# A change to a kernel

A Trainium2 kernel in Tile. Each change is traced through the code before it is run; then its result is given, and at the end why.

## The inputs

From the reference program:

~~~python
D_MODEL = 1024
BATCH = 1
SEQ = 1024
DEPTH = 2
N_MIXERS = 2
N_MLSTM_LAYERS = (DEPTH + 1) // 2
N_CONV_LAYERS = DEPTH // 2
MLSTM_INNER = 2 * D_MODEL
MLSTM_HEADS = 4
MLSTM_HEAD_DIM = MLSTM_INNER // MLSTM_HEADS
QKV_BLOCK = 4
MLSTM_CONV = 4
CHUNK = 64
CONF_KERNEL = 31
D_FF = 2816
FFN_CONV = 3
EPS = 1e-6
kernel_name = "hybrid_mlstm_conformer_convffn_adaln"
_first_inputs = setup_inputs
_narrow_inputs = setup_inputs
~~~

The reference program's inputs, by name, type and shape:

~~~text
x: float32 [1, 1024, 1024]
c: float32 [1, 1024]
ada_w: float32 [2, 1024, 6144]
ada_b: float32 [2, 6144]
norm_mix_g: float32 [2, 1024]
norm_ffn_g: float32 [2, 1024]
final_g: float32 [1024]
mlstm_w_up: float32 [1, 1024, 4096]
mlstm_conv_w: float32 [1, 4, 2048]
mlstm_conv_b: float32 [1, 2048]
mlstm_wq: float32 [1, 512, 4, 4]
mlstm_wk: float32 [1, 512, 4, 4]
mlstm_wv: float32 [1, 512, 4, 4]
mlstm_w_if: float32 [1, 6144, 8]
mlstm_b_if: float32 [1, 8]
mlstm_ln_w: float32 [1, 2048]
mlstm_skip: float32 [1, 2048]
mlstm_w_down: float32 [1, 2048, 1024]
conf_w_pw1: float32 [1, 1024, 2048]
conf_b_pw1: float32 [1, 2048]
conf_dw_w: float32 [1, 31, 1024]
conf_dw_b: float32 [1, 1024]
conf_ln_g: float32 [1, 1024]
conf_ln_b: float32 [1, 1024]
conf_w_pw2: float32 [1, 1024, 1024]
conf_b_pw2: float32 [1, 1024]
ffn_w_up: float32 [2, 1024, 5632]
ffn_conv_w: float32 [2, 3, 5632]
ffn_conv_b: float32 [2, 5632]
ffn_w_down: float32 [2, 2816, 1024]
~~~

## The kernel

This version passes the check below. Parts that the changes do not touch are left out, as marked.

~~~python
from contextlib import ExitStack
from itertools import chain
import concourse.bass as bass
import concourse.tile as tile
from concourse import mybir
from concourse._compat import with_exitstack
F32 = mybir.dt.float32
F32R = mybir.dt.float32r
AF = mybir.ActivationFunctionType
ALU = mybir.AluOpType
PSUM = bass.MemoryType.PSUM
DRAM = bass.MemoryType.DRAM
P = 128
D = 1024
S = 1024
DEPTH = 2
KB = D // P
HS = 512
NHALF = S // HS
INNER = 2048
IB = INNER // P
HEADS = 4
CB = IB // HEADS
DH = INNER // HEADS
NJ = S // P
FF = 2816
FB = FF // P
MK = 4
CK = 31
FK = 3
EPS = 1e-6
BIG = 1.0e30
GUARD_MAX = 1.0e17
PAR = {}
# ... lines 35 to 58 left out
NPAR = _n
CON = {}
# ... lines 61 to 64 left out
NCON = _n
ON_PE = (1, 3, 5, 7)
@with_exitstack
def trunk(ctx, tc, a):
    nc = tc.nc
    v, sc, gp, pe = nc.vector, nc.scalar, nc.gpsimd, nc.tensor
    dma = nc.sync.dma_start
    main = ctx.enter_context(tc.tile_pool(name="main", bufs=1))
    hpool = ctx.enter_context(tc.tile_pool(name="hpool", bufs=16))
    wpool = ctx.enter_context(tc.tile_pool(name="wpool", bufs=3))
    tpool = ctx.enter_context(tc.tile_pool(name="tpool", bufs=4))
    psum = ctx.enter_context(tc.tile_pool(name="psum", bufs=8, space=PSUM))
    dpool = ctx.enter_context(tc.tile_pool(name="dpool", bufs=1, space=DRAM))
    def phase(name, bufs=1, side=None):
        return tc.tile_pool(name=name, bufs=bufs, side=side, reuse_waits="tile")
    uid = [0]
    def nm(s):
        uid[0] += 1
        return f"{s}_{uid[0]}"
    def ps(shape=(P, HS)):
        return psum.tile(list(shape), F32, tag="ps", name=nm("ps"), padded_shape=[P, HS])
    def t512(dt=F32, tag="t512"):
        return tpool.tile([P, HS], dt, tag=tag, name=nm(tag))
    par = main.tile([P, NPAR], F32, name="par")
    dma(par, a["par"])
    con = main.tile([P, NCON], F32, name="con")
    dma(con, a["con"])
    def pv(name, *idx):
        o, w = PAR[name]
        i = 0
        dims = {
            "ada_b": (DEPTH, 48),
            "gmix": (DEPTH, KB),
            "gffn": (DEPTH, KB),
            "mcw": (MK, IB),
            "fcw": (DEPTH, FK, 2 * FB),
            "fcb": (DEPTH, 2 * FB),
            "dww": (CK, KB),
        }.get(name, (w,))
        for n, k in zip(dims, idx):
            i = i * n + k
        left = 1
        for n in dims[len(idx):]:
            left *= n
            i *= n
        return par[:, o + i : o + i + left]
    def cv(name):
        o, w = CON[name]
        return con[:, o : o + w]
    ones = main.tile([P, P], F32, name="ones")
    gp.memset(ones, 1.0)
    epst = main.tile([P, 1], F32, name="epst")
    gp.memset(epst, EPS)
    ident = cv("ident")
    x_ = []
    mod = main.tile([P, DEPTH, 48], F32, name="mod")
    sclA = main.tile([P, DEPTH, 2, KB], F32, name="sclA")
    ada_ = []
    def raw_tile():
        return wpool.tile([P, 1024], F32, tag="raw", name=nm("raw"))
    def ada_block(layer, b):
        crep, pool = ada_
        w = pool.tile([P, D], F32, tag="ada", name=nm("ada"), bufs=3)
        dma(w, a["ada"][layer, b])
        v.scalar_tensor_tensor(w, w, 1.0, crep, ALU.mult, ALU.mult, accum_out=mod[:, layer, b : b + 1])
        v.tensor_tensor(mod[:, layer, b : b + 1], mod[:, layer, b : b + 1], pv("ada_b", layer, b), ALU.add)
    def scale_of(layer, which, k0, k1):
        g = pv("gmix" if which == 0 else "gffn", layer)
        b = 24 * which + 8
        v.scalar_tensor_tensor(
            sclA[:, layer, which, k0:k1], mod[:, layer, b + k0 : b + k1], 1.0, g[:, k0:k1], ALU.add, ALU.mult
        )
    def ada_part(layer, part):
        for k in range(KB):
            ada_block(layer, 8 * part + k)
        if part in (1, 4):
            scale_of(layer, part // 3, 0, KB)
    def split(raw, out_hi, out_lo):
        sc.copy(out_hi, raw)
        v.tensor_tensor(out_lo, raw, out_hi.bitcast(F32), ALU.subtract)
    def load_weight(src, tag="wu", pool=wpool, bufs=3):
        r = raw_tile()
        dma(r, src)
        w = pool.tile([P, 2, 1024], F32R, tag=tag, name=nm(tag), bufs=bufs)
        split(r, w[:, 0], w[:, 1])
        return w
    PASS = ((0, 0), (0, 1), (1, 0))
    def proj_k(o, w, acts, k, nk):
        for n, (i, j) in enumerate(PASS):
            pe.matmul(
                o,
                w[:, i, k * P : (k + 1) * P],
                acts[k][:, j, :],
                start=k == 0 and n == 0,
                stop=k == nk - 1 and n == 2,
            )
    def proj(w, acts):
        o = ps()
        for k in range(len(acts)):
            proj_k(o, w, acts, k, len(acts))
        return o
    def rms_scale(x, h, on_pe=False):
        c0 = h * HS
        o = ps()
        if on_pe:
            for k in range(KB):
                s = t512()
                sc.activation(s, x[:, k, c0 : c0 + HS], AF.Square)
                pe.matmul(o, ones, s, start=k == 0, stop=k == KB - 1)
        else:
            acc = t512()
            sc.activation(acc, x[:, 0, c0 : c0 + HS], AF.Square)
            for k in range(1, KB):
                s = t512()
                sc.activation(s, x[:, k, c0 : c0 + HS], AF.Square)
                v.tensor_tensor(acc, acc, s, ALU.add)
            pe.matmul(o, ones, acc, start=True, stop=True)
        r = t512()
        sc.activation(r, o, AF.Sqrt, scale=1.0 / D, bias=epst)
        v.reciprocal(r, r)
        return r
    def htile():
        return hpool.tile([P, 2, HS], F32R, tag="h", name=nm("h"))
    class Norm:
        def __init__(self, x, layer, which, first=None):
            self.args = x, layer, which, first
            self.acts = [None] * NHALF
        def half(self, h):
            if self.acts[h] is not None:
                return self.acts[h]
            x, layer, which, first = self.args
            self.acts[h] = [htile() for _ in range(KB)]
            c0 = h * HS
            r = rms_scale(x, h, on_pe=first is not None)
            for k in range(KB):
                if first is not None and h == 0:
                    first(k)
                A = sclA[:, layer, which, k : k + 1]
                sh = mod[:, layer, 24 * which + k : 24 * which + k + 1]
                t = t512()
                v.scalar_tensor_tensor(t, x[:, k, c0 : c0 + HS], A, r, ALU.mult, ALU.mult)
                hl = self.acts[h][k]
                sc.activation(hl[:, 0], t, AF.Identity, bias=sh)
                v.scalar_tensor_tensor(hl[:, 1], t, sh, hl[:, 0].bitcast(F32), ALU.add, ALU.subtract)
            return self.acts[h]
    def up_stream(srcs, half, lead=3, ws=()):
        ws = dict(enumerate(ws))
        def load(i):
            if i < len(srcs) and i not in ws:
                ws[i] = load_weight(srcs[i])
        for i in range(lead):
            load(i)
        got = []
        for h in range(NHALF):
            acts = half(h)
            os = [ps() for _ in range(lead)]
            for k in range(KB):
                for i in range(lead):
                    proj_k(os[i], ws[i], acts, k, KB)
            got += [(i, h, o) for i, o in enumerate(os)]
        yield from got
        for i in range(lead, len(srcs)):
            load(i)
            load(i + 1)
            for h in range(NHALF):
                yield i, h, proj(ws[i], half(h))
    def conv_tile(pool, nk):
        u = pool.tile([P, nk - 1 + S], F32, tag="u", name=nm("u"), bufs=3)
        gp.memset(u[:, : nk - 1], 0.0)
        return u
    def causal_conv(pool, u, o, h, taps, bias, nk, bufs):
        c0 = h * HS
        sc.copy(u[:, nk - 1 + c0 : nk - 1 + c0 + HS], o)
        c = pool.tile([P, HS], F32, tag="c", name=nm("c"), bufs=bufs)
        sc.activation(c, o, AF.Identity, scale=taps[nk - 1], bias=bias)
        for i in range(nk - 2, -1, -1):
            v.scalar_tensor_tensor(c, u[:, i + c0 : i + c0 + HS], taps[i], c, ALU.mult, ALU.add)
        return c
    def residual(o, gate, m, c0):
        xs = x_[0][:, m, c0 : c0 + HS]
        v.scalar_tensor_tensor(xs, o, gate, xs, ALU.mult, ALU.add)
    def down_one(ws, ins, layer, part, m, h):
        o = ps()
        n, last = 0, 3 * len(ws) - 1
        for w, p in zip(ws, ins):
            for i, j in PASS:
                pe.matmul(o, w[:, i, m * P : (m + 1) * P], p[:, j, :], start=n == 0, stop=n == last)
                n += 1
        residual(o, mod[:, layer, 8 * part + m : 8 * part + m + 1], m, h * HS)
    def down_half(ws, ins, layer, part, h):
        for m in range(KB):
            down_one(ws, ins, layer, part, m, h)
    def ffn(layer, normed, following):
        with phase(nm("ffn"), 2) as fp:
            u, c, p = {}, {}, {}
            carry = fp.tile([P, 4, FK - 1], F32, name=nm("carry"), bufs=1)
            def conv_half(b, h, o):
                taps = [pv("fcw", layer, t, b) for t in range(FK)]
                c[b, h] = causal_conv(fp, u[b], o, h, taps, pv("fcb", layer, b), FK, 4)
                j = b % FB
                if (j, h) in c and (FB + j, h) in c:
                    g, val = c.pop((j, h)), c.pop((FB + j, h))
                    sc.activation(g, g, AF.Silu)
                    v.tensor_tensor(val, g, val, ALU.mult)
                    p[j, h] = fp.tile([P, 2, HS], F32R, tag="p", name=nm("p"), bufs=6)
                    split(val, p[j, h][:, 0], p[j, h][:, 1])
            def downs(js):
                return [load_weight(a["fdown"][layer, j], "wd", fp, 2) for j in js]
            def flush(j):
                ws = downs((j, j + 1))
                for m in range(KB):
                    for h in range(NHALF):
                        down_one(ws, [p[j, h], p[j + 1, h]], layer, 5, m, h)
            order = [b for j in range(FB) for b in (j, FB + j)]
            cut = 2 * (FB - 2)
            for i, h, o in up_stream([a["fup"][layer, b] for b in order[:cut]], normed.half):
                b = order[i]
                if h == 0:
                    u[b] = conv_tile(fp, FK)
                conv_half(b, h, o)
                if h == NHALF - 1 and b >= FB and b % 2 == FB % 2 and b > FB:
                    flush(b - FB - 2)
            tail = (FB - 4, FB - 2)
            for h in range(NHALF):
                for i, b in enumerate(order[cut:]):
                    o = proj(load_weight(a["fup"][layer, b]), normed.half(h))
                    if h and i == 0:
                        following()
                    u[b] = conv_tile(fp, FK)
                    edge = u[b][:, HS : HS + FK - 1]
                    if h:
                        gp.tensor_copy(edge, carry[:, i])
                    conv_half(b, h, o)
                    if not h:
                        gp.tensor_copy(carry[:, i], edge)
                for j in tail:
                    down_half(downs((j, j + 1)), [p[j, h], p[j + 1, h]], layer, 5, h)
    def mlstm(normed, keep, k1, es1, es_x0):
        xc_d = [dpool.tile([P, S], F32, name=f"xc_d{j}") for j in range(IB)]
        sz_d = [dpool.tile([P, S], F32, name=f"sz_d{j}") for j in range(IB)]
        hn_d = [dpool.tile([P, S], F32, name=f"hn_d{j}") for j in range(IB)]
        v_d = [dpool.tile([NJ, P, DH], F32, name=f"v_d{h}") for h in range(HEADS)]
        rows_d = dpool.tile([2, HEADS, S], F32, name="rows_d")
        if True:
            m4 = keep.tile([P, 2, IB, 4], F32, name="m4")
            biases = keep.tile([P, HEADS, NJ, NJ], F32, name="biases")
            vmean = keep.tile([P, HEADS, NJ], F32, name="vmean")
            mask4 = cv("mask4")
            g2 = k1.tile([P, IB, 9], F32, name="g2")
            g1r = k1.tile([P, 2, IB, 8], F32R, name="g1r")
            gst = [k1.tile([P, P], F32R, name=f"gst{i}") for i in range(2)]
            for g in gst:
                gp.memset(g.bitcast(F32), 0.0)
            grow = k1.tile([16, S], F32, name="grow")
            gtok = k1.tile([P, NJ, 8], F32, name="gtok")
            stream = up_stream([a["mup"][j] for j in range(2 * IB)], normed.half, 2)
            stream = chain([next(stream)], stream)
            with phase("m0", 1) as mp:
                wxt = mp.tile([P, IB * 4 * 4 + 3 * IB * 8 * 4], F32, name="wxt")
                dma(wxt, a["wx"])
                wkx = wxt[:, : IB * 16].rearrange("p (j i o) -> p j i o", j=IB, i=4)
                wif = [
                    wxt[:, IB * 16 + n * IB * 32 : IB * 16 + (n + 1) * IB * 32].rearrange(
                        "p (j g o) -> p j g o", j=IB, g=8
                    )
# ... lines 330 to 333 left out
                def fold(out, wsmall, wide, n):
                    b = wsmall.rearrange("p j (u o) -> p j u o", u=1).broadcast_to([P, IB, n, 4])
                    v.tensor_tensor(wide, wide, b, ALU.mult)
                    v.tensor_reduce(out, wide, mybir.AxisListType.X, ALU.add)
                wk4 = mp.tile([P, IB, 4], F32, name="wk4", bufs=1)
                dma(wk4, a["wk"])
                g1 = mp.tile([P, IB, 8], F32, name="g1", bufs=1)
                g1k = mp.tile([P, IB, 8], F32, name="g1k", bufs=1)
                mm = mp.tile([P, IB, 4], F32, name="mm", bufs=1)
# ... lines 343 to 347 left out
                fold(mm, wq, wkx, 4)
                v.tensor_scalar(mm, mm, float(DH) ** -0.5, None, ALU.mult)
                m4r = mp.tile([P, 2, IB, 4], F32R, name="m4r", bufs=1)
                split(mm, m4r[:, 0], m4r[:, 1])
                v.tensor_copy(m4, m4r.bitcast(F32))
                split(g1, g1r[:, 0], g1r[:, 1])
            es_x0.close()
            with ExitStack() as es:
                mp = es.enter_context(phase("m1", 2))
                def post(j, u, xc, xr):
                    gs = gst[j % 2]
                    gp.tensor_copy(gs[:, 0:8], g1r[:, 0, j, :].bitcast(F32))
                    gp.tensor_copy(gs[:, 8:16], g1r[:, 1, j, :].bitcast(F32))
                    for h in range(NHALF):
                        sl = slice(h * HS, (h + 1) * HS)
                        og = ps()
                        pe.matmul(og, gs, xr[h][:, 0], start=True, stop=False)
                        pe.matmul(og, gs, xr[h][:, 1], start=False, stop=True)
                        if j == 0:
                            v.tensor_copy(grow[:, sl], og[:16, :])
                        else:
                            v.tensor_tensor(grow[:, sl], og[:16, :], grow[:, sl], ALU.add)
                    bv = mp.tile([P, 137], F32, tag="bv", name=nm("bv"))
                    gp.tensor_tensor(
# ... lines 372 to 377 left out
                    vt = mp.tile([P, NJ, P], F32, tag="vt", name=nm("vt"))
# ... lines 379 to 402 left out
                for i, h, o in stream:
                    if h == 0:
                        us[i] = conv_tile(mp, MK)
                        xcs[i] = mp.tile([P, S], F32, tag="xc", name=nm("xc"))
# ... lines 407 to 411 left out
                    xr = mp.tile([P, 2, HS], F32R, tag="xr", name=nm("xr"), bufs=4)
# ... lines 413 to 421 left out
                def gates():
# ... lines 423 to 435 left out
                    gord = gpool.tile([P, 8, NJ], F32, name="gord", bufs=1)
# ... lines 437 to 442 left out
                    R = HEADS * NJ
                    rt = lambda n, w=P: gpool.tile([R, w], F32, name=n, bufs=1)
# ... lines 445 to 468 left out
                    row = gpool.tile([1, 2, HEADS, NJ], F32, name="grow2", bufs=1)
# ... lines 470 to 474 left out
                    mrow = gpool.tile([1, HEADS, NJ + 1], F32, name="mrow", bufs=1)
# ... lines 476 to 480 left out
                    mpc = gpool.tile([1, HEADS, NJ], F32, name="mpc", bufs=1)
# ... lines 482 to 493 left out
                    v.tensor_scalar(tmp, tmp, GUARD_MAX, None, ALU.min)
                    dma(rows_d[1].rearrange("h (j t) -> (h j) t", t=P), tmp)
                    kt = gpool.tile([1, HEADS, NJ * NJ], F32, name="kt", bufs=1)
                    v.memset(kt, 0.0)
                    for d in range(1, NJ):
                        n = NJ - d
                        step = NJ + 1
                        dst = kt[:, :, d : d + step * (n - 1) + 1 : step]
                        src = kt[:, :, d - 1 : d - 1 + step * (n - 1) + 1 : step]
                        v.tensor_tensor(dst, src, row[:, 0, :, d - 1 : NJ - 1], ALU.add)
                    yield
                    ok = ps()
                    pe.matmul(
                        ok[:, : HEADS * NJ * NJ],
                        ones[:1, :],
                        kt.rearrange("p h n -> p (h n)"),
                        start=True,
                        stop=True,
                    )
                    at = gpool.tile([P, R], F32, name="gat", bufs=1)
                    oa = ps()
                    pe.transpose(oa[:, :R], A, ident[:R, :R])
                    v.tensor_copy(at, oa[:, :R])
                    v.tensor_tensor(
# ... lines 518 to 523 left out
                for i, h, o in stream:
                    j = i - IB
                    if h == 0:
                        sz = gpool.tile([P, S], F32, tag="sz", name=nm("sz"))
                    sc.activation(sz[:, h * HS : (h + 1) * HS], o, AF.Silu)
                    if h == NHALF - 1:
                        dma(sz_d[j], sz)
                        next(gate_steps, None)
                        for b in range(5 * j, 5 * j + 5):
                            ada_block(*((0, 16 + b) if b < 32 else (1, b - 32)))
                scale_of(0, 1, 0, KB)
                scale_of(1, 0, 0, KB)
                scale_of(1, 1, 0, KB)
            es1.close()
            with phase("m2", 2) as mp:
                spilled = (hn_d, xc_d, sz_d)
                early = {}
                def tail(n):
                    early[n, 0] = gated(n, 0, spilled, htile())
                    early[n, 1] = gated(n, 1, spilled, htile())
                finish = attention(mp, xc_d, v_d, hn_d, rows_d, m4, biases, vmean, tail)
                g = [[], []]
                def half(h):
                    for j in range(len(g[h]), KB):
                        if (j, h) not in early:
                            early[j, h] = gated(j, h, spilled, htile())
                        g[h].append(early[j, h])
                    return g[h]
                stream = up_stream([a["mdown"][m] for m in range(KB)], half, 2)
                stream = chain([next(stream)], stream)
                finish()
        return stream, spilled
    def attention(mp, xc_d, v_d, hn_d, rows_d, m4, biases, vmean, tail):
        mask4 = cv("mask4")
        nJ = HS // P
        heads, units = {}, {}
        def load_keys(hd):
            xr, ms = [], []
            for cc in range(CB):
                j = hd * CB + cc
                m = mp.tile([P, 2, P], F32R, tag="ms", name=nm("ms"), bufs=4)
                for i in range(2):
                    gp.tensor_tensor(
                        m[:, i].rearrange("p (n o) -> p n o", o=4),
                        m4[:, i, j : j + 1, :].broadcast_to([P, 32, 4]),
                        mask4.rearrange("p (n u) -> p n u", u=1).broadcast_to([P, 32, 4]),
                        ALU.mult,
                    )
                ms.append(m)
                r = raw_tile()
                dma(r, xc_d[j])
                ts = [htile() for _ in range(NHALF)]
                for h, t in enumerate(ts):
                    split(r[:, h * HS : (h + 1) * HS], t[:, 0], t[:, 1])
                xr.append(ts)
            heads[hd] = [xr, ms, None]
        def load_values(hd):
            vr = []
            for I2 in range(NJ // 2):
                r = raw_tile()
                r3 = r.rearrange("p (i c) -> p i c", i=2)
                dma(r3, v_d[hd][2 * I2 : 2 * I2 + 2].rearrange("i s c -> s i c"))
                pool, tag = ((wpool, "wu"), (mp, "vr"))[I2 % 2]
                t = pool.tile([P, 2, 2, DH], F32R, tag=tag, name=nm("vr"), bufs=3)
                for i in range(2):
                    I = 2 * I2 + i
                    b = vmean[:, hd, I : I + 1]
                    sc.activation(t[:, 0, i], r3[:, i], AF.Identity, bias=b)
                    v.scalar_tensor_tensor(
                        t[:, 1, i], r3[:, i], b, t[:, 0, i].bitcast(F32), ALU.add, ALU.subtract
                    )
                vr.append(t)
            heads[hd][2] = vr
        def queries(hd, hf):
            xr, ms, _ = heads[hd]
            c0 = hf * HS
            mr = mp.tile([P, HS], F32, tag="mr", name=nm("mr"))
            dma(mr, rows_d[0, hd : hd + 1, c0 : c0 + HS].broadcast_to([P, HS]))
            grep = mp.tile([P, HS], F32, tag="grep", name=nm("grep"))
            dma(grep, rows_d[1, hd : hd + 1, c0 : c0 + HS].broadcast_to([P, HS]))
            mdg = mp.tile([P, nJ, P], F32, tag="mdg", name=nm("mdg"))
# ... lines 605 to 611 left out
            for cc in range(CB):
# ... lines 613 to 615 left out
                q = mp.tile([P, 2, HS], F32R, tag="q", name=nm("q"), bufs=6)
# ... lines 617 to 619 left out
        def span(hf, I):
            vlo = max(0, (I - nJ * hf) * P)
            return vlo, min(vlo, HS - 256)
        def scores(hd, hf, I):
# ... lines 624 to 638 left out
            w = mp.tile([P, HS], F32, tag="w", name=nm("w"), bufs=2)
# ... lines 640 to 646 left out
            pt = mp.tile([P, 2, HS], F32R, tag="pt", name=nm("pt"), bufs=3)
# ... lines 648 to 650 left out
            if I == 0:
                un["acc"] = mp.tile([P, HS], F32, tag="acc", name=nm("acc"))
                gp.tensor_copy(un["acc"], w)
# ... lines 654 to 673 left out
        def evacuate(hd, hf):
            un = units[hd, hf]
            sq = un["sq"] = t512()
            un["nsb"] = []
            for cc in range(CB):
                t = mp.tile([P, HS], F32, tag="nsb", name=nm("nsb"), bufs=4)
                sc.copy(t, un["num"][cc])
                un["nsb"].append(t)
                s = sq if cc == 0 else t512()
                sc.activation(s, t, AF.Square)
                if cc:
                    v.tensor_tensor(sq, sq, s, ALU.add)
        def finish(hd, hf):
            un = units.pop((hd, hf))
            od = ps()
            pe.matmul(od, ones, un["acc"], start=True, stop=True)
            ov = ps()
            pe.matmul(ov, ones, un["sq"], start=True, stop=True)
            dg = t512()
            sc.activation(dg, od, AF.Abs)
            v.tensor_tensor(dg, dg, un["grep"], ALU.max)
            sc.activation(dg, dg, AF.Square, scale=EPS ** 0.5)
            v.scalar_tensor_tensor(dg, ov, 1.0 / DH, dg, ALU.mult, ALU.add)
            sc.activation(dg, dg, AF.Sqrt)
            v.reciprocal(dg, dg)
            for cc in range(CB):
                t = un["nsb"][cc]
                v.tensor_tensor(t, t, dg, ALU.mult)
                dma(hn_d[hd * CB + cc][:, hf * HS : (hf + 1) * HS], t)
        items = [(hd, hf, I) for hd in range(HEADS) for hf in range(NHALF) for I in range(nJ * (hf + 1))]
        LAG = 2
# ... lines 705 to 708 left out
        for n in range(len(items) + LAG):
# ... lines 710 to 721 left out
            if n >= LAG:
                hd, hf, I = items[n - LAG]
                values(hd, hf, I)
                if done:
                    finish(*done)
                    done = None
                if I == nJ * (hf + 1) - 1:
                    evacuate(hd, hf)
                    done = (hd, hf)
        return lambda: finish(*done)
    def gated(j, h, spilled, t):
        hn_d, xc_d, sz_d = spilled
        sl = slice(h * HS, (h + 1) * HS)
        r = raw_tile()
        hn, xc = r[:, :HS], r[:, HS:]
        sz = t512()
        dma(hn, hn_d[j][:, sl])
        dma(xc, xc_d[j][:, sl])
        dma(sz, sz_d[j][:, sl])
        sc.activation(xc, xc, AF.Identity, scale=pv("skip", j))
        v.scalar_tensor_tensor(hn, hn, pv("lnw", j), xc, ALU.mult, ALU.add)
        v.tensor_tensor(hn, hn, sz, ALU.mult)
        split(hn, t[:, 0], t[:, 1])
        return t
    def mlstm_down(stream, spilled, following):
        L = 0
        x = x_[0]
        gate = lambda m: mod[:, L, 16 + m : 17 + m]
        for k in range(KB):
            dma(x[:, k, :], a["x"][:, k, :])
        with phase("m3", 15) as mp:
            g = [[], []]
            def gate_next(h):
                t = mp.tile([P, 2, HS], F32R, tag="go", name=nm("go"))
                g[h].append(gated(KB + len(g[h]), h, spilled, t))
            for i, h, o in stream:
                residual(o, gate(i), i, h * HS)
                if h and i:
                    gate_next(0)
            gate_next(0)
            for h in range(NHALF):
                for m in range(KB):
                    o = proj(load_weight(a["mdown"][KB + m]), g[h])
                    if h and m == 1:
                        following()
                    residual(o, gate(m), m, h * HS)
                    if not h:
                        gate_next(1)
    def conformer(normed, es_x, following):
        L = 1
        order = [b for j in range(KB) for b in (j, KB + j)]
        stream = up_stream([a["pw1"][b] for b in order], normed.half, 2)
        stream = chain([next(stream)], stream)
        x_d = dpool.tile([P, KB, S], F32, name="x_d")
        for k in range(KB):
            dma(x_d[:, k, :], x_[0][:, k, :])
        es_x.close()
        es_y = ExitStack()
        yp = es_y.enter_context(phase("cy", side="right"))
        ys = [yp.tile([P, S], F32, name=f"cy{j}") for j in range(KB)]
        gb2 = yp.tile([P, KB], F32, name="gb2")
        v.tensor_tensor(gb2, mod[:, L, 16:24], pv("bpw2"), ALU.mult)
        def natural(j, h):
            y = ys[j][:, h * HS : (h + 1) * HS]
            if j in ON_PE:
                r = HS // 4
                return ys[j].rearrange("p (r n) -> p n r", r=4)[:, h * r : (h + 1) * r, :]
            return y
        def like(j, ap):
            return ap.rearrange("p (n r) -> p n r", r=4) if j in ON_PE else ap
        with phase("conf", 2) as cp:
            n4 = 4 * len(ON_PE)
            w4 = raw_tile()[:, : n4 * 36].rearrange("p (g i) -> p g i", i=36)
            dma(w4, a["w4"])
            dwb4 = cp.tile([P, 64], F32, name="dwb4", bufs=1)
            dma(dwb4, a["dwb4"])
            w4r = cp.tile([P, 2, n4, 36], F32R, name="w4r", bufs=1)
            split(w4, w4r[:, 0], w4r[:, 1])
            mask32 = dwb4[:, 32:64].rearrange("p (u c) -> p u c", u=1)
            pads = []
            for i in range(2):
                t = cp.tile([P, 4, 2, 8 + S // 4], F32R, name=f"u4_{i}", bufs=1)
                gp.memset(t[:, :, :, 0:8].bitcast(F32), 0.0)
                pads.append(t)
            def conv_pe(j, U):
                u4 = pads[ON_PE.index(j) % 2]
                for g in range(4):
                    for r in range(4):
                        dma(
                            u4[32 * r : 32 * r + 32, g, :, 8:].bitcast(F32),
                            U[32 * g : 32 * g + 32, :, r, :].bitcast(F32),
                        )
                return u4
            def conv_pe_group(j, u4, g):
                G = 4 * j + g
                wd = cp.tile([P, 2, 36, 32], F32R, tag="wband", name=nm("wband"))
                for i in range(2):
                    gp.tensor_tensor(
                        wd[:, i],
                        w4r[:, i, 4 * ON_PE.index(j) + g].rearrange("p (d u) -> p d u", u=1).bitcast(F32).broadcast_to([P, 36, 32]),
                        mask32.broadcast_to([P, 36, 32]),
                        ALU.mult,
                    )
                o = ps()
# ... lines 826 to 844 left out
            def conv_dve(j, u, h):
                c0 = h * HS
                y = ys[j][:, c0 : c0 + HS]
                sc.activation(
                    y,
                    u[:, CK - 1 + c0 : CK - 1 + c0 + HS],
                    AF.Identity,
                    scale=pv("dww", CK - 1, j),
                    bias=pv("dwb", j),
                )
                for t in range(CK - 1):
                    v.scalar_tensor_tensor(y, u[:, t + c0 : t + c0 + HS], pv("dww", t, j), y, ALU.mult, ALU.add)
            os, us, later = {}, {}, []
            for i, h, o in stream:
# ... lines 859 to 865 left out
                if j in ON_PE:
                    if h == 0:
                        us[j] = cp.tile([P, 2, 4, S // 4], F32R, tag="cU", name=nm("cU"), bufs=1)
# ... lines 869 to 873 left out
                else:
                    if h == 0:
                        us[j] = cp.tile([P, CK - 1 + S], F32, tag="cu", name=nm("cu"), bufs=3)
# ... lines 877 to 891 left out
        x_[0] = x = xpool.tile([P, KB, S], F32, name="x2")
        for k in range(KB):
            dma(x[:, k, :], x_d[:, k, :])
            v.tensor_scalar(x[:, k, :], x[:, k, :], gb2[:, k : k + 1], None, ALU.add)
        s8 = [[], []]
        def layer_norm(h):
            sl = slice(h * HS, (h + 1) * HS)
            acc = t512()
            v.tensor_copy(like(0, acc), natural(0, h))
            for j in range(1, KB):
                v.tensor_tensor(like(j, acc), natural(j, h), like(j, acc), ALU.add)
            om = ps()
            pe.matmul(om, ones, acc, start=True, stop=True)
            mu = acc
            sc.mul(mu, om, 1.0 / D)
            sq = t512()
            for j in range(KB):
                y = natural(j, h)
                v.tensor_tensor(y, y, like(j, mu), ALU.subtract)
                s = sq if j == 0 else t512()
                sc.activation(like(j, s), y, AF.Square)
                if j:
                    v.tensor_tensor(sq, sq, s, ALU.add)
            yield
            ov = ps()
            pe.matmul(ov, ones, sq, start=True, stop=True)
            r = t512()
            sc.activation(r, ov, AF.Sqrt, scale=1.0 / D, bias=epst)
            v.reciprocal(r, r)
            for j in range(KB):
                y = natural(j, h)
                t = t512()
                v.scalar_tensor_tensor(
                    like(j, t), y, pv("clng")[:, j : j + 1], like(j, r), ALU.mult, ALU.mult
                )
                sc.activation(t, t, AF.Silu, bias=pv("clnb")[:, j : j + 1])
                s8[h].append(htile())
                split(t, s8[h][j][:, 0], s8[h][j][:, 1])
            yield
        for _ in layer_norm(0):
            pass
        second = layer_norm(1)
        for h in range(NHALF):
            for m in range(KB):
                w = load_weight(a["pw2"][m])
                o = proj(w, s8[h])
                if not h and m in (1, 3):
                    next(second)
                if h and m == 1:
                    following()
                residual(o, mod[:, L, 16 + m : 17 + m], m, h * HS)
        es_y.close()
        return x
    def first(k):
        ada_block(0, 8 + k)
        ada_block(0, k)
        scale_of(0, 0, k, k + 1)
    es0, es1 = ExitStack(), ExitStack()
    mkeep = es0.enter_context(phase("mkeep"))
    mk1 = es1.enter_context(phase("mk1"))
    crep = mk1.tile([P, D], F32, name="crep")
    dma(crep, a["crep"])
    sc.activation(crep, crep, AF.Silu)
    ada_.extend((crep, mk1))
    es_x0 = ExitStack()
    xp = es_x0.enter_context(phase("x0"))
    x0 = xp.tile([P, KB, S], F32, name="x0")
    for h in range(NHALF):
        for k in range(KB):
            dma(x0[:, k, h * HS : (h + 1) * HS], a["x"][:, k, h * HS : (h + 1) * HS])
    normed = Norm(x0, 0, 0, first)
    stream, spilled = mlstm(normed, mkeep, mk1, es1, es_x0)
    es0.close()
    es_x = ExitStack()
    xpool = es_x.enter_context(phase("xpool"))
    x = xpool.tile([P, KB, S], F32, name="x")
    x_.append(x)
    n1 = Norm(x, 0, 1)
    mlstm_down(stream, spilled, lambda: n1.half(0))
    n2 = Norm(x, 1, 0)
    ffn(0, n1, lambda: n2.half(0))
    n3 = []
    def begin_ffn():
        n3.append(Norm(x_[0], 1, 1))
        n3[0].half(0)
    x = conformer(n2, es_x, begin_ffn)
    def final(h):
        c0 = h * HS
        r = rms_scale(x, h)
        for k in range(KB):
            xs = x[:, k, c0 : c0 + HS]
            v.scalar_tensor_tensor(xs, xs, pv("gfin")[:, k : k + 1], r, ALU.mult, ALU.mult)
            dma(a["out"][:, k, c0 : c0 + HS], xs)
    ffn(1, n3[0], lambda: final(0))
    final(1)
def layout(inp):
    import numpy as np
    f = {k: np.asarray(t) for k, t in inp.items()}
    def col(t):
        t = t.reshape(-1, t.shape[-1])
        return t.reshape(t.shape[0], -1, P).transpose(2, 0, 1).reshape(P, -1)
    def blocks(w):
        k, m = w.shape
        return w.reshape(k // P, P, m // P, P).transpose(2, 1, 0, 3).reshape(m // P, P, k)
    def small(w):
        return w.reshape(IB, P, 4).transpose(1, 0, 2).reshape(P, IB * 4)
    parts = {
        "ada_b": col(f["ada_b"]),
        "gmix": col(f["norm_mix_g"]),
        "gffn": col(f["norm_ffn_g"]),
        "gfin": col(f["final_g"][None]),
        "mcw": col(f["mlstm_conv_w"][0]),
        "mcb": col(f["mlstm_conv_b"]),
# ... lines 1005 to 1024 left out
    o = CON["mask4"][0]
    con[:, o : o + 32] = np.arange(P)[:, None] // 4 == np.arange(32)[None]
    o = CON["sel16"][0]
    con[:16, o : o + 8] = np.arange(16)[:, None] % 8 == np.arange(8)[None]
    dw = np.zeros((CK + 9, D), np.float32)
    dw[5 : 5 + CK] = f["conf_dw_w"][0]
# ... lines 1031 to 1058 left out
def kernel(**inputs):
# ... lines 1060 to 1064 left out
    aps = {
        k: nc.dram_tensor(f"in_{k}", t.shape, mybir.dt.from_np(t.dtype), kind="ExternalInput").ap()
        for k, t in arrays.items()
    }
    aps["out"] = nc.dram_tensor("out_y", (P, KB, S), F32, kind="ExternalOutput").ap()
# ... lines 1070 to 1075 left out
~~~

## The check

Each version is built for the chip and then run in the instruction-level simulator with its race detector on. The run must end, and the outputs must be finite and agree with the reference within bounds. A version can fail by a data race, a semaphore race, a deadlock, NaN or inf, wrong values, a read of memory that it has not written, or a refusal by the build. The simulator fills memory that was never written with NaN and refuses most reads of bytes that still belong to an earlier tile. Tile gives a tile its slot at its first write; tiles of one tag take their slots in the order in which the code first writes them, while other ready work may be reordered; a deadlock over slots is found when the kernel is built.

## Change 1, to the kernel above

~~~diff
--- before.py
+++ after.py
@@ -163,71 +163,112 @@
         for k in range(len(acts)):
             proj_k(o, w, acts, k, len(acts))
         return o
-    def rms_scale(x, h, on_pe=False):
-        c0 = h * HS
-        o = ps()
-        if on_pe:
-            for k in range(KB):
-                s = t512()
-                sc.activation(s, x[:, k, c0 : c0 + HS], AF.Square)
-                pe.matmul(o, ones, s, start=k == 0, stop=k == KB - 1)
-        else:
-            acc = t512()
-            sc.activation(acc, x[:, 0, c0 : c0 + HS], AF.Square)
-            for k in range(1, KB):
-                s = t512()
-                sc.activation(s, x[:, k, c0 : c0 + HS], AF.Square)
-                v.tensor_tensor(acc, acc, s, ALU.add)
-            pe.matmul(o, ones, acc, start=True, stop=True)
-        r = t512()
-        sc.activation(r, o, AF.Sqrt, scale=1.0 / D, bias=epst)
+    def inverse_rms(total):
+        r = t512()[:, : total.shape[1]]
+        sc.activation(r, total, AF.Sqrt, scale=1.0 / D, bias=epst)
         v.reciprocal(r, r)
         return r
+    def rms_scale(x, c0, n=HS):
+        o = ps()[:, :n]
+        acc = t512()[:, :n]
+        sc.activation(acc, x[:, 0, c0 : c0 + n], AF.Square)
+        for k in range(1, KB):
+            s = t512()[:, :n]
+            sc.activation(s, x[:, k, c0 : c0 + n], AF.Square)
+            v.tensor_tensor(acc, acc, s, ALU.add)
+        pe.matmul(o, ones, acc, start=True, stop=True)
+        return inverse_rms(o)
     def htile():
         return hpool.tile([P, 2, HS], F32R, tag="h", name=nm("h"))
     class Norm:
-        def __init__(self, x, layer, which, first=None):
-            self.args = x, layer, which, first
-            self.acts = [None] * NHALF
-        def half(self, h):
-            if self.acts[h] is not None:
-                return self.acts[h]
-            x, layer, which, first = self.args
-            self.acts[h] = [htile() for _ in range(KB)]
-            c0 = h * HS
-            r = rms_scale(x, h, on_pe=first is not None)
+        def __init__(self, x, layer, which):
+            self.x, self.layer, self.which = x, layer, which
+            self.acts = [[], []]
+            self.r = [None, None]
+        def affine(self, k):
+            layer, which = self.layer, self.which
+            b = 24 * which + k
+            return sclA[:, layer, which, k : k + 1], mod[:, layer, b : b + 1]
+        def stats(self, h):
+            if self.r[h] is None:
+                self.r[h] = rms_scale(self.x, h * HS)
+        def apply(self, h, k):
+            if k < len(self.acts[h]):
+                return
+            A, sh = self.affine(k)
+            t = t512()
+            v.scalar_tensor_tensor(t, self.x[:, k, h * HS : (h + 1) * HS], A, self.r[h], ALU.mult, ALU.mult)
+            hl = htile()
+            sc.activation(hl[:, 0], t, AF.Identity, bias=sh)
+            v.scalar_tensor_tensor(hl[:, 1], t, sh, hl[:, 0].bitcast(F32), ALU.add, ALU.subtract)
+            self.acts[h].append(hl)
+        def prepare(self, h):
+            self.stats(h)
             for k in range(KB):
-                if first is not None and h == 0:
-                    first(k)
-                A = sclA[:, layer, which, k : k + 1]
-                sh = mod[:, layer, 24 * which + k : 24 * which + k + 1]
-                t = t512()
-                v.scalar_tensor_tensor(t, x[:, k, c0 : c0 + HS], A, r, ALU.mult, ALU.mult)
-                hl = self.acts[h][k]
-                sc.activation(hl[:, 0], t, AF.Identity, bias=sh)
-                v.scalar_tensor_tensor(hl[:, 1], t, sh, hl[:, 0].bitcast(F32), ALU.add, ALU.subtract)
-            return self.acts[h]
-    def up_stream(srcs, half, lead=3, ws=()):
+                self.apply(h, k)
+    class FirstNorm(Norm):
+        def stats(self, h):
+            sl = slice(h * HS, (h + 1) * HS)
+            o = ps()
+            for k in range(KB):
+                s = t512()
+                sc.activation(s, self.x[:, k, sl], AF.Square)
+                pe.matmul(o, ones, s, start=k == 0, stop=k == KB - 1)
+            r = inverse_rms(o)
+            for k in range(KB):
+                v.tensor_tensor(self.x[:, k, sl], self.x[:, k, sl], r, ALU.mult)
+        def apply(self, h, k):
+            if h == 0:
+                ada_block(0, 8 + k)
+                ada_block(0, k)
+                scale_of(0, 0, k, k + 1)
+            A, sh = self.affine(k)
+            xs = self.x[:, k, h * HS : (h + 1) * HS]
+            hl = htile()
+            sc.activation(hl[:, 0], xs, AF.Identity, scale=A, bias=sh)
+            sc.activation(xs, xs, AF.Identity, scale=A, bias=sh)
+            (v, gp)[h].tensor_tensor(hl[:, 1], xs, hl[:, 0].bitcast(F32), ALU.subtract)
+            self.acts[h].append(hl)
+    class Ready:
+        def __init__(self, make):
+            self.acts = [[], []]
+            self.make = make
+        def stats(self, h):
+            pass
+        def apply(self, h, k):
+            self.acts[h].append(self.make(h, k))
+    def up_stream(srcs, src, lead=3, both=False, ws=()):
         ws = dict(enumerate(ws))
         def load(i):
             if i < len(srcs) and i not in ws:
                 ws[i] = load_weight(srcs[i])
         for i in range(lead):
             load(i)
-        got = []
-        for h in range(NHALF):
-            acts = half(h)
-            os = [ps() for _ in range(lead)]
+        os = [[ps() for _ in range(lead)] for h in range(NHALF)]
+        def lead_step(h, k):
+            src.apply(h, k)
+            for i in range(lead):
+                proj_k(os[h][i], ws[i], src.acts[h], k, KB)
+        src.stats(0)
+        if both:
+            src.stats(1)
             for k in range(KB):
-                for i in range(lead):
-                    proj_k(os[i], ws[i], acts, k, KB)
-            got += [(i, h, o) for i, o in enumerate(os)]
-        yield from got
+                for h in range(NHALF):
+                    lead_step(h, k)
+        else:
+            for h in range(NHALF):
+                for k in range(KB):
+                    lead_step(h, k)
+                    if (h, k) == (0, 2):
+                        src.stats(1)
+        first = [(i, h) for h in range(NHALF) for i in range(lead)]
+        for i, h in sorted(first) if both else first:
+            yield i, h, os[h][i]
         for i in range(lead, len(srcs)):
             load(i)
             load(i + 1)
             for h in range(NHALF):
-                yield i, h, proj(ws[i], half(h))
+                yield i, h, proj(ws[i], src.acts[h])
     def conv_tile(pool, nk):
         u = pool.tile([P, nk - 1 + S], F32, tag="u", name=nm("u"), bufs=3)
         gp.memset(u[:, : nk - 1], 0.0)
@@ -277,7 +318,7 @@
                         down_one(ws, [p[j, h], p[j + 1, h]], layer, 5, m, h)
             order = [b for j in range(FB) for b in (j, FB + j)]
             cut = 2 * (FB - 2)
-            for i, h, o in up_stream([a["fup"][layer, b] for b in order[:cut]], normed.half):
+            for i, h, o in up_stream([a["fup"][layer, b] for b in order[:cut]], normed):
                 b = order[i]
                 if h == 0:
                     u[b] = conv_tile(fp, FK)
@@ -287,7 +328,7 @@
             tail = (FB - 4, FB - 2)
             for h in range(NHALF):
                 for i, b in enumerate(order[cut:]):
-                    o = proj(load_weight(a["fup"][layer, b]), normed.half(h))
+                    o = proj(load_weight(a["fup"][layer, b]), normed.acts[h])
                     if h and i == 0:
                         following()
                     u[b] = conv_tile(fp, FK)
@@ -299,7 +340,7 @@
                         gp.tensor_copy(carry[:, i], edge)
                 for j in tail:
                     down_half(downs((j, j + 1)), [p[j, h], p[j + 1, h]], layer, 5, h)
-    def mlstm(normed, keep, k1, es1, es_x0):
+    def mlstm(normed, x0, keep, k1, es1, es_x0):
         xc_d = [dpool.tile([P, S], F32, name=f"xc_d{j}") for j in range(IB)]
         sz_d = [dpool.tile([P, S], F32, name=f"sz_d{j}") for j in range(IB)]
         hn_d = [dpool.tile([P, S], F32, name=f"hn_d{j}") for j in range(IB)]
@@ -317,7 +358,11 @@
                 gp.memset(g.bitcast(F32), 0.0)
             grow = k1.tile([16, S], F32, name="grow")
             gtok = k1.tile([P, NJ, 8], F32, name="gtok")
-            stream = up_stream([a["mup"][j] for j in range(2 * IB)], normed.half, 2)
+            lead = 3
+            ws = [load_weight(a["mup"][j]) for j in range(lead)]
+            for k in range(0, KB, 2):
+                dma(x0[:, k : k + 2, HS:], a["x"][:, k : k + 2, HS:])
+            stream = up_stream([a["mup"][j] for j in range(2 * IB)], normed, lead, True, ws)
             stream = chain([next(stream)], stream)
             with phase("m0", 1) as mp:
                 wxt = mp.tile([P, IB * 4 * 4 + 3 * IB * 8 * 4], F32, name="wxt")
@@ -542,14 +587,9 @@
                     early[n, 0] = gated(n, 0, spilled, htile())
                     early[n, 1] = gated(n, 1, spilled, htile())
                 finish = attention(mp, xc_d, v_d, hn_d, rows_d, m4, biases, vmean, tail)
-                g = [[], []]
-                def half(h):
-                    for j in range(len(g[h]), KB):
-                        if (j, h) not in early:
-                            early[j, h] = gated(j, h, spilled, htile())
-                        g[h].append(early[j, h])
-                    return g[h]
-                stream = up_stream([a["mdown"][m] for m in range(KB)], half, 2)
+                def ready(h, k):
+                    return early[k, h] if (k, h) in early else gated(k, h, spilled, htile())
+                stream = up_stream([a["mdown"][m] for m in range(KB)], Ready(ready), 2)
                 stream = chain([next(stream)], stream)
                 finish()
         return stream, spilled
@@ -770,7 +810,7 @@
     def conformer(normed, es_x, following):
         L = 1
         order = [b for j in range(KB) for b in (j, KB + j)]
-        stream = up_stream([a["pw1"][b] for b in order], normed.half, 2)
+        stream = up_stream([a["pw1"][b] for b in order], normed, 2)
         stream = chain([next(stream)], stream)
         x_d = dpool.tile([P, KB, S], F32, name="x_d")
         for k in range(KB):
@@ -942,10 +982,6 @@
                 residual(o, mod[:, L, 16 + m : 17 + m], m, h * HS)
         es_y.close()
         return x
-    def first(k):
-        ada_block(0, 8 + k)
-        ada_block(0, k)
-        scale_of(0, 0, k, k + 1)
     es0, es1 = ExitStack(), ExitStack()
     mkeep = es0.enter_context(phase("mkeep"))
     mk1 = es1.enter_context(phase("mk1"))
@@ -956,28 +992,27 @@
     es_x0 = ExitStack()
     xp = es_x0.enter_context(phase("x0"))
     x0 = xp.tile([P, KB, S], F32, name="x0")
-    for h in range(NHALF):
-        for k in range(KB):
-            dma(x0[:, k, h * HS : (h + 1) * HS], a["x"][:, k, h * HS : (h + 1) * HS])
-    normed = Norm(x0, 0, 0, first)
-    stream, spilled = mlstm(normed, mkeep, mk1, es1, es_x0)
+    for k in range(0, KB, 2):
+        dma(x0[:, k : k + 2, :HS], a["x"][:, k : k + 2, :HS])
+    normed = FirstNorm(x0, 0, 0)
+    stream, spilled = mlstm(normed, x0, mkeep, mk1, es1, es_x0)
     es0.close()
     es_x = ExitStack()
     xpool = es_x.enter_context(phase("xpool"))
     x = xpool.tile([P, KB, S], F32, name="x")
     x_.append(x)
     n1 = Norm(x, 0, 1)
-    mlstm_down(stream, spilled, lambda: n1.half(0))
+    mlstm_down(stream, spilled, lambda: n1.prepare(0))
     n2 = Norm(x, 1, 0)
-    ffn(0, n1, lambda: n2.half(0))
+    ffn(0, n1, lambda: n2.prepare(0))
     n3 = []
     def begin_ffn():
         n3.append(Norm(x_[0], 1, 1))
-        n3[0].half(0)
+        n3[0].prepare(0)
     x = conformer(n2, es_x, begin_ffn)
     def final(h):
         c0 = h * HS
-        r = rms_scale(x, h)
+        r = rms_scale(x, c0)
         for k in range(KB):
             xs = x[:, k, c0 : c0 + HS]
             v.scalar_tensor_tensor(xs, xs, pv("gfin")[:, k : k + 1], r, ALU.mult, ALU.mult)
~~~

### Trace

1. The diff, hunk by hunk.
 - `rms_scale` takes `c0, n` and loses its PE branch. `inverse_rms` is new (tags `t512`, `ps`).
 - `Norm` is split into `stats`, `apply` and `prepare`. `FirstNorm` normalises `x0` in place. `Ready` wraps `gated`.
 - `up_stream` creates `2*lead` PSUM tiles, interleaves `apply` with the matmuls, and takes `both`.
 - `ffn` passes `normed` and reads `normed.acts[h]`.
 - `mlstm` takes `x0`, preloads three weights, loads the second half of `x0`, and uses lead 3 with `both`.
 - The mdown stream uses `Ready(ready)`; `conformer` passes `normed`.
 - `first` goes away; the `x0` loads are paired over k; callers use `prepare`; `final` passes `c0`.

2. Does every byte of `x0` have a writer before its first read? In `trunk`, k = 0, 2, 4, 6 loads `x0[:, k : k + 2, :HS]`, which is k rows 0..7, columns 0..511. In `mlstm`, the same k values load `HS:`, columns 512..1023. Both are traced before `next(stream)`, where the generator body first runs. `stats(0)` reads columns 0..511 and `stats(1)` reads 512..1023, so both are covered.

3. Values of the first norm. `stats` squares on ScalarE and accumulates with `start=k == 0, stop=k == KB - 1` in one bank. It then forms r and multiplies all eight blocks of that half by it.
 - `apply(h, k)` writes `hl[:, 0]` as the rounded A*x*r+sh, then rewrites `xs` with the same expression in fp32, then subtracts.
 - Could the in-place write come before the high part reads `xs`? Both are `sc.activation`, high part first, and Tile tracks the overlap on `x0`. The subtract reads the later `xs`.
 - The old code formed (x*A)*r + sh; the difference is rounding only. The low part is taken against the same fp32 value that it corrects.
 - Each pair (h, k) is applied once, so `xs` is not transformed twice.

4. Is the modulation ready? In `both` mode the order is (h0,k0), (h1,k0), (h0,k1) and so on. At h == 0, `ada_block(0, 8 + k)`, `ada_block(0, k)` and `scale_of(0, 0, k, k + 1)` write `mod` columns 8+k and k and `sclA` column k. `affine(k)` reads `sclA[..., k]` and `mod[:, 0, k]`. h = 1 follows h = 0 for each k. `ada_.extend((crep, mk1))` comes before `mlstm`. This closes.

5. Operand legality. `scale=A` with `bias=sh` are per-partition [P,1] SBUF operands, which the Trainium skill's ScalarE page gives as inputs of the affine. For h = 1, `gp.tensor_tensor` reads `xs` and `hl[:, 0]` and writes `hl[:, 1]`: all SBUF, no PSUM. Its F32R output is the form the kernel already uses in `gp.tensor_tensor(m[:, i]...)` with an F32R tile. `total.shape[1]` is 512 for both the tile and the slice, so r keeps full width.

6. PSUM slots in the first stream (8 slots). `stats(0)` and `stats(1)` each write one tile, read by the Sqrt and then free. At k = 0 the three tiles of `os[0]` and then the three of `os[1]` are first written. The peak is 6 held plus up to 2 statistics tiles, which is 8.
 - Six accumulation groups are open at once; each is its own one-bank tile, so a `start` clears only its own bank's bits.
 - In m1, `sorted(first)` yields (0,0), (0,1), (1,0), (1,1), (2,0), (2,1). After block 0 is consumed 4 tiles remain held, leaving 4 free. The visible `og` tiles are each consumed by the `grow` copy or add at once.
 - Part of `post` (lines 379 to 402) and the call site are left out, so whether it holds more than the free slots together cannot be seen.

7. Would the yield order break `u` (bufs 3), `xc` (2) or `xr` (4)? The old lead 2 yielded (0,0), (1,0), (0,1), (1,1), keeping two blocks open. The new order keeps one open before the next begins. Pressure falls.

8. Weights. `ws = [load_weight(...) for j in range(lead)]` takes all three `wu` slots; `dict(enumerate(ws))` stops `load(0..2)` from loading again. `load(3)` is traced after the six yields, and block 0's matmuls are all inside the lead, so its slot comes free. At i = 3, blocks 3 and 4 load; at i = 4, block 5 loads. A middle trip holds at most i and i+1 plus one draining. `raw` tiles are freed by their splits. No cycle appears.

9. Non-`both` streams. For `ffn`, `prepare(0)` has filled `acts[0]`, so `stats(0)` returns and `apply(0, k)` returns. After (0,2), `stats(1)` runs `rms_scale` on columns 512..1023, and r[1] stays in one `t512` slot until `apply(1, 7)`.
 - Slots: acc and the rotating s come before r; later one t per k beside r. That fits 4 slots, as nothing else in the `ffn` and `conformer` streams takes `t512` before the lead ends.
 - PSUM: 3 for `os[0]`, 1 for statistics, 3 for `os[1]`, so 7.
 - Is x complete in half 1 at that point? `mlstm_down` traces every `residual` before `ffn` starts, and `ffn(0)` finishes before `conformer`. The dependencies cover it.
 - `prepare(0)` runs where `half(0)` ran: after the h = 0 residuals.

10. `acts` indexing. `lead_step(h, k)` appends entry k and then `proj_k` reads `acts[k]`. After the lead, `len(src.acts[h])` is 8 for both halves, so `proj` covers all k with a correct stop. `normed.acts[h]` in the `ffn` tail is therefore full. `htile` first writes are 8 + 8 within 16 slots, and `prepare` of the next norm needs 8 at a time when the old half 0 has had its last use, at h = 1, i = 0.

11. `Ready`. `ready(h, k)` maps to `early[k, h]` and `gated(k, h, ...)`, matching `gated(j, h, ...)` and the keys `early[n, 0]`, `early[n, 1]`. Blocks 0..7 belong to heads 0 and 1, whose `hn_d` rows come from `finish` calls traced before the last one.
 - The pending `finish()` after `next(stream)` needs od and ov: 2 plus 4 held is 6 banks. Its `sq` keeps one `t512` slot while `gated` cycles `sz` through the other three.
 - The order of `htile` writes is h0 k0..7 then h1, as before.

12. End of `x0`. `es_x0.close()` follows m0, and every `x0` access lies inside the lead run by `next(stream)`. Nothing reads the altered `x0` later: `mlstm_down` reloads x from `a["x"]`. The pool's reuse waits cover the rewrites. The gp reads of `xs` are tracked accesses too.

13. Weighing. No fault is found in the printed lines. The riskiest new access is the in-place rewrite of `x0` in `FirstNorm.apply`, closed by the program order of the two activations and the subtract, plus the reload of x from DRAM. The remaining doubt is the PSUM pressure of lead 3 against the unseen part of `post`, where the free slots should be enough. The forecast is a pass.

Verdict before the run: it passes the check (chance of passing: 86 in 100).

### Result

The version passed the check.

## Why change 1 passed

A near version deadlocked:

~~~text
DeadlockException: Deadlock detected!
Tile u_102_749 (needed by I-750, InstMemset from kernel.py::274) is waiting for a slot of tag 'u' of pool 'm1' (bufs=3); all of that tag's slots are held by u_65_572, u_69_585, u_73_598.
Tile bv_111_808 (needed by I-809, InstTensorTensor from kernel.py::416) is waiting for a slot of tag 'bv' of pool 'm1' (bufs=2); all of that tag's slots are held by bv_83_643, bv_92_689.
Tile xc_74_600 (needed by I-607, InstActivation from kernel.py::456) is waiting for a slot of tag 'xc' of pool 'm1' (bufs=2); all of that tag's slots are held by xc_66_574, xc_70_587.
[cut]
~~~

From that version to this one:

~~~diff
--- before.py
+++ after.py
@@ -262,7 +262,7 @@
                     if (h, k) == (0, 2):
                         src.stats(1)
-        for h in range(NHALF):
-            for i in range(lead):
-                yield i, h, os[h][i]
+        first = [(i, h) for h in range(NHALF) for i in range(lead)]
+        for i, h in sorted(first) if both else first:
+            yield i, h, os[h][i]
         for i in range(lead, len(srcs)):
             load(i)
~~~

The place most easily broken is the order in which `up_stream` hands its lead blocks to the m1 loop. There `if h == 0:` opens a `u` tile (`bufs=3`) and an `xc` tile of [P, S], both halves wide. Tag `xc` sits in `phase("m1", 2)` without a `bufs` of its own, so it has two slots. The change raises `lead` to 3.

With `both` set, `sorted(first)` yields (0,0), (0,1), (1,0), (1,1), (2,0), (2,1), so a block's two halves come together and it can be finished before two later blocks open.

The near version yielded (0,0), (1,0), (2,0) first. Its message names what follows: `xc_74_600` waits while `xc_66_574` and `xc_70_587` hold both slots, and `u_65_572`, `u_69_585`, `u_73_598` hold all of `u`. The third block opens before the first two have their second half. Likely, that second half's work cannot overtake the third block's tiles of another tag, such as `xr`; the message does not print that link.

The lead of 2 in the kernel before the change opened only two blocks, which two `xc` slots hold. The deciding rule, from the text of the check: tiles of one tag take slots in the order the code first writes them. The deadlock was found while building, so no program reached the simulator.

On a chip. No chip run of this version is shown, and a pass in the simulator leaves that open.

The trace in hindsight. The forecast was right. Step 7 decided it: it counts `u` 3, `xc` 2, `xr` 4 and finds one block open at a time. Step 13 instead ranks the rewrite of `x0` as riskiest.

Step 1 is false in giving `inverse_rms` the tag `ps`: it takes only a `t512` tile, and its callers take the `ps` tile.

Step 11 is false for the early tiles in "The order of `htile` writes is h0 k0..7 then h1": `tail` writes `early[n, 0]`, then `early[n, 1]`, in turn.

Step 12 is false in "every `x0` access lies inside the lead run by `next(stream)`": the loads are traced before it, as step 2 says.

Step 6 rested on the left-out part of `post`; the pass settles its doubt about PSUM slots in the build.

To carry over. When a lead over several blocks grows, list its yield order and count, per tag, the tiles opened at the first half and kept to the second; compare with that tag's `bufs`, here three blocks against two `xc` slots.
